# A change to a kernel

A Trainium2 kernel in Tile. Each change is traced through the code before it is run; then its result is given, and at the end why.

## The inputs

From the reference program:

~~~python
D_MODEL = 1024
BATCH = 1
SEQ = 512
DEPTH = 2
D_PLE = 256
D_LRU = 3 * D_MODEL // 4
D_RET = 3 * D_MODEL // 4
D_SGU = D_MODEL // 2
D_MIX = D_LRU + D_RET + D_SGU
LRU_BLOCKS = 8
LRU_BLOCK_DIM = D_LRU // LRU_BLOCKS
CONV_WIDTH = 4
LRU_C = 8.0
RET_HEADS = 6
RET_HEAD_DIM = D_RET // RET_HEADS
RET_CHUNK = 128
ROPE_BASE = 10000.0
SGU_GROUPS = 4
SGU_GROUP_DIM = D_SGU // SGU_GROUPS
SGU_CHUNK = 128
D_IN = 2 * D_LRU + 4 * D_RET + 3 * D_SGU
EPS = 1e-6
kernel_name = "hymba_lru_retention_sgu_trunk"
_first_inputs = setup_inputs
_narrow_inputs = setup_inputs
~~~

The reference program's inputs, by name, type and shape:

~~~text
x: float32 [1, 512, 1024]
p: float32 [2, 1, 512, 256]
positions: int32 [1, 512]
mix_norm: float32 [2, 1024]
w_in: float32 [2, 1024, 6144]
lru_conv_w: float32 [2, 4, 768]
lru_conv_b: float32 [2, 768]
lru_w_a: float32 [2, 8, 96, 96]
lru_b_a: float32 [2, 768]
lru_w_x: float32 [2, 8, 96, 96]
lru_b_x: float32 [2, 768]
lru_lambda: float32 [2, 768]
ret_norm: float32 [2, 768]
sgu_ln_g: float32 [2, 512]
sgu_ln_b: float32 [2, 512]
sgu_w_s: float32 [2, 4, 128, 128]
sgu_b_s: float32 [2, 4, 128]
w_out: float32 [2, 2048, 1024]
ple_norm: float32 [2, 1024]
w_ple_gate: float32 [2, 1024, 1024]
w_ple_proj: float32 [2, 256, 1024]
final_norm: float32 [1024]
~~~

## The kernel

This version passes the check below.

~~~python
from collections import deque
from contextlib import ExitStack
import numpy as np
import concourse.bass as bass
import concourse.tile as tile
from concourse import mybir
from concourse._compat import with_exitstack
F32 = mybir.dt.float32
F32R = mybir.dt.float32r
I32 = mybir.dt.int32
AF = mybir.ActivationFunctionType
ALU = mybir.AluOpType
P = 128
DM, S, DEPTH = 1024, 512, 2
KD = DM // P
NH, DH = 6, 128
D_LRU, D_RET, D_SGU = 768, 768, 512
RET_DECAY = 1.0 - 2.0 ** (-5.0 - np.arange(6))
CHUNK_DECAY = [float(x) for x in RET_DECAY**128]
OFF = {"xl": 0, "gl": 768, "q": 1536, "k": 2304, "v": 3072, "gr": 3840, "u": 4608, "vs": 5120, "gs": 5632}
EPS = 1e-6
LB, NB = 96, 8
LRU_AT = {0: 0, 1: 1, 3: 2}
LRU_GROUPS = [(0, 1, 2), (3, 4, 5), (6, 7)]
RSQRT_MAGIC = 1597463007.0
ROUND = 12582912.0
V_MIX, V_PLE, V_FIN, V_CW, V_CB, V_BA, V_BX, V_LAM, V_RN = 0, 16, 32, 40, 88, 100, 116, 132, 148
V_LG, V_LB, NVEC = 160, 168, 176
LOOK = 4
WARM = 11
def plan():
    out = []
    for l in range(DEPTH):
        out += [(l, "in", OFF["xl"] + P * f, 1024) for f in range(6)]
        for c in range(2):
            out += [(l, "inv", (OFF["vs"] + 256 * c, kh), 1024) for kh in range(2)]
        for c in range(4):
            if c in LRU_AT:
                out += [(l, "lg", LRU_AT[c], 2 * LB * len(LRU_GROUPS[LRU_AT[c]]))]
            out += [(l, "in", OFF["u"] + P * c, 1024), (l, "in", OFF["gs"] + P * c, 1024)]
        for h in range(NH):
            if h % 2 == 0:
                out += [(l, "inv", (OFF["v"] + P * h, kh), 1024) for kh in range(2)]
            if h == 0:
                out += [(l, "osg", f, 1024) for f in range(4)]
            out += [(l, "in", OFF[n] + P * h, 1024) for n in ("k", "q", "gr")]
        out += [(l, "in", OFF["gl"] + P * f, 1024) for f in range(6)]
        for f in range(0, 8, 2):
            out += [(l, "oret", f, 768), (l, "oret", f + 1, 768), (l, "olru", f, 768), (l, "olru", f + 1, 768)]
        out += [(l, "p", 0, 1024)]
        for f in range(8):
            out += [(l, "gate", P * f, 1024)]
            if f % 4 == 0:
                out += [(l, "pp", f // 4, 1024)]
    return out
def rows(chunk):
    return LB if chunk[1] == "lg" else P
SLOTS = [
    {"y": range(0, 16), "xc": list(range(16, 28)) + list(range(36, 40)), "lru": range(16, 28), "sgu": range(28, 36), "ret": range(28, 40), "p": range(32, 36)},
    {"y": range(16, 32), "xc": range(0, 16), "lru": range(0, 12), "sgu": range(32, 40), "ret": list(range(32, 40)) + list(range(12, 16)), "p": range(0, 4)},
    {"y": range(0, 0)},
]
@with_exitstack
def trunk(ctx, tc, a):
    nc = tc.nc
    cp = ctx.enter_context(tc.tile_pool(name="cp", bufs=1))
    wp = ctx.enter_context(tc.tile_pool(name="wp", bufs=4))
    tp = ctx.enter_context(tc.tile_pool(name="tp", bufs=2))
    ps = ctx.enter_context(tc.tile_pool(name="ps", bufs=4, space=bass.MemoryType.PSUM))
    V, SC, G, T = nc.vector, nc.scalar, nc.gpsimd, nc.tensor
    def f32(t):
        return t.bitcast(F32)
    def act_tiles(slots, name):
        t = [cp.tile([P, S], F32R, tag=f"a{s}", name=f"{name}{i}") for i, s in enumerate(slots)]
        return list(zip(t[0::2], t[1::2]))
    chunks = plan()
    offs = np.concatenate([[0], np.cumsum([rows(c) * c[3] for c in chunks])])
    st = {"raw": 0, "cv": 0, "use": 0}
    raws, ready = {}, {}
    def halves(i, n):
        return [slice(0, n // 2), slice(n // 2, n)] if i < 2 else [slice(0, n)]
    def emit_raw():
        i = st["raw"]
        n, m = chunks[i][3], rows(chunks[i])
        r = wp.tile([P, 1024], F32, tag="raw", name=f"raw{i}", bufs=2)
        src = a["wall"][int(offs[i]) : int(offs[i + 1])].rearrange("(p c) -> p c", p=m)
        for c in halves(i, n):
            nc.sync.dma_start(out=r[:m, c], in_=src[:, c])
        raws[i] = r
        st["raw"] += 1
    def emit_cv():
        i = st["cv"]
        l, kind, _, n = chunks[i]
        r = raws.pop(i)
        if kind == "p":
            x = act_tiles(SLOTS[l]["p"], f"p{l}_")
            for k in range(2):
                SC.copy(x[k][0], r[:, S * k : S * k + S])
                V.tensor_sub(x[k][1], r[:, S * k : S * k + S], f32(x[k][0]))
            ready[i] = x
        else:
            hi = wp.tile([P, 1024], F32R, tag="whi", name=f"whi{i}")
            lo = wp.tile([P, 1024], F32R, tag="wlo", name=f"wlo{i}")
            m = rows(chunks[i])
            for c in halves(i, n):
                if i < 2:
                    V.tensor_copy(hi[:m, c], r[:m, c])
                else:
                    SC.copy(hi[:m, c], r[:m, c])
                V.tensor_sub(lo[:m, c], r[:m, c], f32(hi[:m, c]))
            ready[i] = (hi, lo)
        st["cv"] += 1
    def prefetch(upto):
        while st["cv"] < min(upto, len(chunks)):
            while st["raw"] < min(st["cv"] + 2, len(chunks)):
                emit_raw()
            emit_cv()
    def take(l, kind, idx):
        i = st["use"]
        assert chunks[i][:3] == (l, kind, idx), (chunks[i], l, kind, idx)
        prefetch(i + 1)
        st["use"] += 1
        return ready.pop(i)
    bg = deque()
    side = []
    def step(pe, evict=None, look=LOOK, n_bg=3, pre=None):
        prefetch(st["use"] + look)
        pe()
        for e in side:
            e[0] -= 1
        while side and side[0][0] <= 0:
            side.pop(0)[1]()
        for _ in range(min(n_bg, len(bg))):
            bg.popleft()()
        if pre:
            pre()
        if evict:
            evict()
    def drain():
        while bg:
            bg.popleft()()
    def mm3(out, wh, wl, xh, xl, first, last):
        T.matmul(out, wh, xh, start=first, stop=False)
        T.matmul(out, wh, xl, start=False, stop=False)
        T.matmul(out, wl, xh, start=False, stop=last)
    def bank(tag="mm", bufs=4, shape=(P, S), name="acc"):
        return ps.tile(list(shape), F32, tag=tag, name=name, bufs=bufs)
    cst = cp.tile([P, 4], F32, name="cst")
    V.memset(cst[:, 0:1], float(np.float32(np.pi / 2)))
    V.memset(cst[:, 1:2], 1e-34)
    SC.activation(cst[:, 2:3], cst[:, 0:1], AF.Square)
    vec = cp.tile([P, NVEC], F32, name="vec")
    nc.scalar.dma_start(out=vec, in_=a["vecs"])
    hT = cp.tile([P, KD, S], F32, name="hT")
    for d in range(KD):
        nc.sync.dma_start(out=hT[:, d, :], in_=a["xT"][:, d, :])
        if d < 2:
            emit_raw()
    spt = tp.tile([P, S], F32, tag="r0", name="spt", bufs=3)
    lam, *sp_tmp = [spt[:, 2 * NB * i : 2 * NB * i + 2 * NB] for i in range(5)]
    nc.sync.dma_start(out=lam, in_=a["vecs"][:, V_LAM : V_LAM + 2 * NB])
    ident = cp.tile([P, P], F32, name="ident")
    nc.sync.dma_start(out=ident, in_=a["ident"])
    inv = cp.tile([P, 2], F32, name="inv")
    nc.sync.dma_start(out=inv, in_=a["rope_c"])
    retc = cp.tile([P, 3 * NH], F32, name="retc")
    nc.sync.dma_start(out=retc, in_=a["ret_c"])
    posi = tp.tile([P, S], I32, tag="m2", name="posi")
    nc.sync.dma_start(out=posi, in_=a["positions"].partition_broadcast(P))
    ones = cp.tile([P, P], F32, name="ones")
    V.memset(ones, 1.0)
    mask = cp.tile([P, P], F32, name="mask")
    G.affine_select(mask, ones, pattern=[[1, P]], compare_op=ALU.is_ge, fill=0.0, base=0, channel_multiplier=-1)
    onesr = cp.tile([P, P], F32R, name="onesr")
    V.tensor_copy(onesr, ones)
    warm = bank("o", 1, name="warm")
    for _ in range(WARM):
        T.matmul(warm[:, :P], ones, ones, start=True, stop=True)
    def ret_c(i, h):
        return retc[:, NH * i + h : NH * i + h + 1]
    def col(base, i):
        return vec[:, base + i : base + i + 1]
    def rsqrt(v, n):
        y = tp.tile([P, n], F32, tag="rs_y", name="rs_y", bufs=4)
        t = tp.tile([P, n], F32, tag="rs_t", name="rs_t", bufs=4)
        V.tensor_scalar(y.bitcast(I32), v.bitcast(I32), -0.5, RSQRT_MAGIC, op0=ALU.mult, op1=ALU.add)
        for _ in range(3):
            V.tensor_mul(t, y, y)
            V.scalar_tensor_tensor(t, t, -0.5, v, op0=ALU.mult, op1=ALU.mult)
            V.scalar_tensor_tensor(y, t, 1.5, y, op0=ALU.add, op1=ALU.mult)
        return y
    nrm = {}
    def norm_tile(d, wbase, x):
        h = hT[:, d, :]
        if x is not None:
            SC.activation(x[d][0], h, AF.Copy, scale=col(wbase, d))
            V.scalar_tensor_tensor(x[d][1], h, col(wbase, d), f32(x[d][0]), op0=ALU.mult, op1=ALU.subtract)
        norm_square(d, slice(0, S))
    def norm_square(d, c):
        n = c.stop - c.start
        sq = tp.tile([P, S], F32, tag="sq", name=f"sq{d}")
        SC.activation(sq[:, :n], hT[:, d, c], AF.Square)
        if d == 0:
            nrm["acc"] = tp.tile([P, S], F32, tag="nacc", name="nacc", bufs=1)
            nrm["sq0"] = sq
        elif d == 1:
            V.tensor_add(nrm["acc"], nrm["sq0"], sq)
        else:
            if n < S and d == KD - 1:
                nrm["last"] = sq
            else:
                (V if d == KD - 1 else G).tensor_add(nrm["acc"][:, c], nrm["acc"][:, c], sq[:, :n])
    def norm_stat(t0=0, nt=4, diag=True):
        v = tp.tile([P, nt], F32, tag="nv", name="nv")
        if diag:
            pst = bank("st", 1, (P, 4), name="nst")
            for t in range(nt):
                T.matmul(pst[:, t : t + 1], nrm["acc"][:, P * (t0 + t) : P * (t0 + t) + P], ones[:, 0:1], start=True, stop=True)
            V.tensor_scalar(v, pst, 1.0 / DM, EPS, op0=ALU.mult, op1=ALU.add)
        else:
            pst = [bank(tag, 1, (P, 1), name="nst" + tag) for tag in ("st", "o")]
            for t in range(nt):
                T.matmul(pst[t], nrm["acc"][:, P * (t0 + t) : P * (t0 + t) + P], ones[:, 0:1], start=True, stop=False)
            for t in range(nt):
                T.matmul(pst[t], nrm["last"][:, P * t : P * t + P], ones[:, 0:1], start=False, stop=True)
            for t in range(nt):
                V.tensor_scalar(v[:, t : t + 1], pst[t], 1.0 / DM, EPS, op0=ALU.mult, op1=ALU.add)
        r = rsqrt(v, nt)
        if not diag:
            return r
        rh = tp.tile([P, 4], F32R, tag="rh", name="rh")
        rl = tp.tile([P, 4], F32R, tag="rl", name="rl")
        V.tensor_copy(rh, r)
        V.tensor_sub(rl, r, f32(rh))
        nrm["dg"] = [tp.tile([P, S], F32R, tag=t, name="n" + t, bufs=b) for t, b in (("dg", 1), ("sq", 2))]
        for x, dg in zip((rh, rl), nrm["dg"]):
            for t in range(4):
                V.tensor_scalar(dg[:, P * t : P * t + P], ident, f32(x)[:, t : t + 1], None, op0=ALU.mult)
        nrm["r"] = r
    def norm_bcast():
        R = bank("st", 1, name="nR")
        T.matmul(R, onesr, nrm["dg"][0], start=True, stop=False)
        T.matmul(R, onesr, nrm["dg"][1], start=False, stop=True)
        nrm["R"] = tp.tile([P, S], F32, tag="R", name="R", bufs=1)
        SC.copy(nrm["R"], R)
        rn = tp.tile([P, 8], F32, tag="rn", name="rn")
        V.tensor_copy(rn[:, 0:4], nrm["r"])
        V.tensor_mul(rn[:, 4:8], nrm["r"], nrm["r"])
        nrm["rn"] = rn
    def feat_steps(l, y, kinds, evicts, look=LOOK, n_bg=3, mid=None):
        accs = []
        def pe():
            ws = [take(l, *k) for k in kinds]
            for _ in kinds:
                accs.append(bank())
            for k in range(KD):
                for acc, (wh, wl) in zip(accs, ws):
                    mm3(acc, wh[:, P * k : P * k + P], wl[:, P * k : P * k + P], *y[k], k == 0, k == KD - 1)
            if mid:
                mid()
        step(pe, lambda: [e(acc) for e, acc in zip(evicts, accs)], look=look, n_bg=n_bg)
    def tok_steps(l, y, off, evict):
        ws = []
        for th in range(2):
            accs = []
            def pe():
                if not ws:
                    ws.extend([take(l, "inv", (off, 0)), take(l, "inv", (off, 1))])
                acc = bank(shape=(P, 2, 256))
                accs.append(acc)
                for j in range(2):
                    t = slice(P * (2 * th + j), P * (2 * th + j) + P)
                    for k in range(KD):
                        wh, wl = ws[k // 4]
                        c = slice(256 * (k % 4), 256 * (k % 4) + 256)
                        mm3(acc[:, j, :], y[k][0][:, t], y[k][1][:, t], wh[:, c], wl[:, c], k == 0, k == KD - 1)
            step(pe, lambda: evict(th, accs[0]), look=LOOK if th == 0 else LOOK - 2)
    def split_to(x, src, e=None):
        SC.copy(x[0], src)
        (e or V).tensor_sub(x[1], src, f32(x[0]))
    def silu_scaled(acc, name):
        x = tp.tile([P, S], F32, tag="sg", name=f"sx{name}", bufs=3)
        V.tensor_mul(x, acc, nrm["R"])
        g = tp.tile([P, S], F32, tag="sgm", name=f"sg{name}", bufs=1)
        SC.activation(g, x, AF.Sigmoid)
        V.tensor_mul(x, x, g)
        return x
    cosT = cp.tile([P, S], F32, name="cosT")
    sinT = cp.tile([P, S], F32, name="sinT")
    def parts(x, bits, n):
        out = []
        for _ in range(n):
            if x == 0.0:
                break
            e = np.floor(np.log2(x))
            q = 2.0 ** (e - bits + 1)
            h = np.floor(x / q) * q
            out.append(float(h))
            x -= h
        return out
    def rope_tables():
        ang = tp.tile([P, S], F32, tag="m2", name="ang")
        n1 = tp.tile([P, S], F32, tag="r0", name="n1", bufs=3)
        n2 = tp.tile([P, S], F32, tag="r1", name="n2", bufs=3)
        big = 2 * np.pi * 2.0**14
        c1 = parts(big, 9, 7)
        c2 = parts(2 * np.pi, 9, 5)
        def red(n, c):
            return lambda: V.scalar_tensor_tensor(ang, n, -c, ang, op0=ALU.mult, op1=ALU.add)
        def first():
            V.tensor_copy(ang, posi)
            V.tensor_scalar(ang, ang, inv[:, 0:1], None, op0=ALU.mult)
        def rnd(n, m):
            def f():
                V.tensor_scalar(n, ang, float(1.0 / m), ROUND, op0=ALU.mult, op1=ALU.add)
                V.tensor_scalar(n, n, -ROUND, None, op0=ALU.add)
            return f
        def last():
            V.tensor_scalar(ang, ang, float(np.float32(3.1415925)), -float(np.float32(3.1415925)), op0=ALU.min, op1=ALU.max)
            SC.activation(sinT, ang, AF.Sin, scale=inv[:, 1:2])
            SC.activation(n1, ang, AF.Abs)
            SC.activation(cosT, n1, AF.Sin, scale=-1.0, bias=cst[:, 0:1])
        low = [red(n1, c) for c in c1[2:]], [red(n2, c) for c in c2[1:]]
        ops = [first, rnd(n1, big), red(n1, c1[0]), red(n1, c1[1]), rnd(n2, 2 * np.pi), red(n2, c2[0])]
        for i in range(max(len(low[0]), len(low[1]))):
            ops += [x[i] for x in low if i < len(x)]
        ops.append(last)
        return ops
    sp4 = cp.tile([P, 2 * NB], F32, name="sp4")
    spm8 = cp.tile([P, 2 * NB], F32, name="spm8")
    def softplus():
        e, d, s, q = sp_tmp
        V.tensor_scalar(d, lam, -1.0, None, op0=ALU.mult)
        V.tensor_tensor(e, lam, d, op=ALU.max)
        SC.activation(e, e, AF.Exp, scale=-1.0)
        V.tensor_scalar(s, e, 2.0, None, op0=ALU.add)
        V.reciprocal(s, s)
        V.tensor_mul(s, s, e)
        V.tensor_mul(q, s, s)
        V.tensor_scalar(e, q, 1.0 / 17, 1.0 / 15, op0=ALU.mult, op1=ALU.add)
        for k in (13, 11, 9, 7, 5, 3, 1):
            V.tensor_mul(e, e, q)
            V.tensor_scalar(e, e, 1.0 / k, None, op0=ALU.add)
        V.tensor_mul(e, e, s)
        V.tensor_scalar(d, d, 0.0, None, op0=ALU.max)
        V.scalar_tensor_tensor(d, e, 2.0, d, op0=ALU.mult, op1=ALU.add)
        V.tensor_scalar(sp4, d, 4.0, None, op0=ALU.mult)
        V.tensor_scalar(spm8, d, -8.0, None, op0=ALU.mult)
    y = act_tiles(SLOTS[0]["y"], "y0_")
    norm_tile(0, V_MIX, y)
    prefetch(1)
    for d in range(1, KD):
        norm_tile(d, V_MIX, y)
    def norm_finish():
        norm_stat()
        norm_bcast()
    for l in range(DEPTH):
        U = cp.tile([LB, NB, S], F32, tag="U", name="U")
        xc = act_tiles(SLOTS[l]["xc"], f"xc{l}_")
        def blocks(c):
            at = P * c
            while at < P * c + P:
                b, r = divmod(at, LB)
                n = min(LB - r, P * c + P - at)
                yield b, r, at - P * c, n
                at += n
        def conv(c):
            def f(acc):
                u = tp.tile([P, S], F32, tag="r1", name=f"xcv{c}", bufs=3)
                xs = tp.tile([P, S], F32, tag="sg", name=f"xs{c}", bufs=3)
                V.tensor_mul(xs, acc, nrm["R"])
                SC.activation(u, xs, AF.Identity, scale=col(V_CW, l * 24 + 18 + c), bias=col(V_CB, l * 6 + c))
                for j in range(1, 4):
                    V.scalar_tensor_tensor(u[:, j:], xs[:, : S - j], col(V_CW, l * 24 + 6 * (3 - j) + c), u[:, j:], op0=ALU.mult, op1=ALU.add)
                for b, r, r0, n in blocks(c):
                    nc.scalar.dma_start(out=U[r : r + n, b, :], in_=u[r0 : r0 + n, :])
                for b in range(NB):
                    if P * c < LB * b + LB <= P * c + P:
                        def sp(b=b):
                            SC.copy(xc[b][0][:LB], U[:, b, :])
                            V.tensor_sub(xc[b][1][:LB], U[:, b, :], f32(xc[b][0])[:LB])
                        bg.append(sp)
            return f
        feat_steps(l, y, [("in", 0), ("in", P)], [conv(0), conv(1)], mid=norm_finish)
        for c in range(2, 6):
            feat_steps(l, y, [("in", P * c)], [conv(c)])
            if l == 0 and c == 3:
                softplus()
                bg.extend(rope_tables())
        rn = nrm["rn"]
        bs = cp.tile([P, 512], F32, tag="qk", name="bs")
        ws = cp.tile([P, 4, P], F32, tag="qq", name="ws")
        bt = cp.tile([P, 512], F32, tag="qt", name="bt")
        nc.sync.dma_start(out=bs, in_=a["sgu_b_s"][l].partition_broadcast(P))
        nc.sync.dma_start(out=ws, in_=a["wsT"][l])
        G.affine_select(ws, ws, pattern=[[0, 4], [1, P]], compare_op=ALU.is_ge, fill=0.0, base=0, channel_multiplier=-1)
        vs = [tp.tile([P, 4, 256], F32, tag="v4", name=f"vs{c}") for c in range(2)]
        bst = tp.tile([P, 4, 2, 6], F32, tag="bst", name="bst", bufs=1)
        mv = tp.tile([P, 4, 2], F32, tag="mv", name="mv", bufs=1)
        def vs_evict(c):
            def f(th, acc):
                SC.copy(vs[c][:, 2 * th : 2 * th + 2, :], acc)
                def stats():
                    for j in range(2):
                        V.bn_stats(bst[:, 2 * th + j, c, :], vs[c][:, 2 * th + j, :])
                bg.append(stats)
            return f
        def ln_apply():
            for t in range(4):
                V.bn_aggr(mv[:, t, :], bst[:, t, :, :])
            vv = tp.tile([P, 4], F32, tag="nv", name="lnv")
            V.tensor_mul(vv, mv[:, :, 1], rn[:, 4:8])
            V.tensor_scalar(vv, vv, EPS, None, op0=ALU.add)
            r = rsqrt(vv, 4)
            V.tensor_mul(r, r, rn[:, 0:4])
            for c in range(2):
                for t in range(4):
                    V.tensor_scalar(vs[c][:, t, :], vs[c][:, t, :], mv[:, t, 0:1], r[:, t : t + 1], op0=ALU.subtract, op1=ALU.mult)
        def bias_rows():
            rs = bank("o", 1, name="rs")
            T.matmul(rs, ones, ws.rearrange("p a b -> p (a b)"), start=True, stop=True)
            for c in range(4):
                g = slice(P * c, P * c + P)
                V.scalar_tensor_tensor(bt[:, g], rs[:, g], col(V_LB, 4 * l + c), bs[:, g], op0=ALU.mult, op1=ALU.add)
        def lru_group(g):
            rts, Ts, sTs, wsg = {}, {}, {}, []
            grp = LRU_GROUPS[g]
            def gate_step(gate, b):
                accs = []
                def pe():
                    if not wsg:
                        wsg.extend(take(l, "lg", g))
                    acc = (bank("sc", 2) if gate else bank())[:LB]
                    accs.append(acc)
                    c = LB * (gate * len(grp) + b - grp[0])
                    mm3(acc, wsg[0][:LB, c : c + LB], wsg[1][:LB, c : c + LB], xc[b][0][:LB], xc[b][1][:LB], True, True)
                def ev():
                    t = tp.tile([P, S], F32, tag=f"r{gate}", name=f"rg{gate}{b}", bufs=3)[:LB]
                    SC.activation(t, accs[0], AF.Sigmoid, bias=col(V_BA if gate == 0 else V_BX, l * NB + b)[:LB])
                    if gate == 0:
                        rts[b] = t
                    else:
                        V.tensor_mul(U[:, b, :], U[:, b, :], t)
                step(pe, ev, look=LOOK if (gate == 0 and b == grp[0]) else LOOK - 1, n_bg=1)
            for b in grp:
                for gate in range(2):
                    gate_step(gate, b)
            def tanh_exp():
                for b in grp:
                    Ts[b] = tp.tile([P, S], F32, tag="r1", name=f"lT{b}", bufs=3)[:LB]
                    SC.activation(Ts[b], rts[b], AF.Tanh, scale=sp4[:LB, l * NB + b : l * NB + b + 1])
                for b in grp:
                    SC.activation(rts[b], rts[b], AF.Exp, scale=spm8[:LB, l * NB + b : l * NB + b + 1])
            def sqrts():
                for o, b in enumerate(grp):
                    sTs[b] = tp.tile([P, S], F32, tag="sq" if o < 2 else "dg", name=f"sT{b}", bufs=2 if o < 2 else 1)[:LB]
                    SC.activation(sTs[b], Ts[b], AF.Sqrt, bias=cst[:LB, 1:2])
            def recur(b):
                def f():
                    u, A = U[:, b, :], rts[b]
                    V.scalar_tensor_tensor(A, A, 1.0, Ts[b], op0=ALU.add, op1=ALU.mult)
                    V.tensor_scalar(A, A, -1.0, 1.0, op0=ALU.mult, op1=ALU.add)
                    V.scalar_tensor_tensor(Ts[b], A, 1.0, sTs[b], op0=ALU.add, op1=ALU.mult)
                    V.tensor_mul(u, u, Ts[b])
                    V.tensor_tensor_scan(u, A, u, 0.0, op0=ALU.mult, op1=ALU.add)
                return f
            bg.extend([tanh_exp, sqrts] + [recur(b) for b in grp])
        for c in range(2):
            tok_steps(l, y, OFF["vs"] + 256 * c, vs_evict(c))
        bg.append(ln_apply)
        drain()
        bias_rows()
        sm = act_tiles(SLOTS[l]["sgu"], f"sm{l}_")
        for c in range(4):
            hold = {}
            def mix():
                mx = bank("o", 1, (P, 4, P), name="mx")
                for n in range(4):
                    T.matmul(mx[:, n, :], vs[c // 2][:, n, P * (c % 2) : P * (c % 2) + P], ws[:, c, :], start=True, stop=True)
                m1 = tp.tile([P, 4, P], F32, tag="nacc", name=f"m1_{c}", bufs=1)
                b = bt[:, P * c : P * c + P].unsqueeze(1).to_broadcast([P, 4, P])
                V.scalar_tensor_tensor(m1, mx, col(V_LG, 4 * l + c), b, op0=ALU.mult, op1=ALU.add)
                m1 = m1.rearrange("p a b -> p (a b)")
                V.tensor_mul(m1, m1, nrm["R"])
                hold["m1"] = m1
            def u_ev(acc):
                hold["m2"] = tp.tile([P, S], F32, tag="m2", name=f"m2_{c}")
                V.tensor_mul(hold["m2"], hold["m1"], acc)
            def g_ev(acc):
                sg = silu_scaled(acc, f"s{c}")
                m2 = hold["m2"]
                def fin(c=c):
                    V.tensor_mul(m2, m2, sg)
                    split_to(sm[c], m2)
                bg.append(fin)
            if c in LRU_AT:
                drain()
                lru_group(LRU_AT[c])
            feat_steps(l, y, [("in", OFF["u"] + P * c)], [u_ev], mid=mix)
            feat_steps(l, y, [("in", OFF["gs"] + P * c)], [g_ev])
        def sgu_out():
            for f in range(4):
                accs = []
                def pe():
                    wh, wl = take(l, "osg", f)
                    for j in range(2):
                        acc = bank()
                        accs.append(acc)
                        for k in range(4):
                            c = slice(256 * k + P * j, 256 * k + P * j + P)
                            mm3(acc, wh[:, c], wl[:, c], *sm[k], k == 0, k == 3)
                def ev():
                    for j in range(2):
                        d = 2 * f + j
                        V.tensor_add(hT[:, d, :], hT[:, d, :], accs[j])
                step(pe, ev)
        rm = None
        v4 = None
        for h in range(NH):
            if h % 2 == 0:
                v4 = tp.tile([P, 4, 256], F32, tag="v4", name=f"v{h}")
                tok_steps(l, y, OFF["v"] + P * h, lambda th, acc: SC.copy(v4[:, 2 * th : 2 * th + 2, :], acc))
            if h == 0:
                drain()
                sgu_out()
                rm = act_tiles(SLOTS[l]["ret"], f"rm{l}_")
            hd = {}
            def rope_ev(nm):
                def f(acc):
                    t = cp.tile([P, S], F32, tag="qt", name=f"rt{nm}{h}")
                    o = cp.tile([P, S], F32, tag="q" + nm, name=f"{nm}{h}")
                    V.tensor_mul(t[0:64, :], acc[64:128, :], sinT[64:128, :])
                    V.tensor_mul(t[64:128, :], acc[0:64, :], sinT[0:64, :])
                    V.tensor_mul(o, acc, cosT)
                    V.tensor_add(o, o, t)
                    hd[nm] = o
                return f
            def g_ev(acc):
                hd["sg"] = silu_scaled(acc, f"r{h}")
            feat_steps(l, y, [("in", OFF["k"] + P * h)], [rope_ev("k")])
            feat_steps(l, y, [("in", OFF["q"] + P * h)], [rope_ev("q")])
            def scores(h=h, hd=hd):
                k, q = hd["k"], hd["q"]
                kf = tp.tile([P, 8], F32, tag="kf", name=f"kf{h}")
                V.tensor_scalar(kf[:, 0:4], rn[:, 4:8], ret_c(0, h), None, op0=ALU.mult)
                V.tensor_scalar(kf[:, 4:8], rn[:, 4:8], ret_c(1, h), None, op0=ALU.mult)
                b = bank("sc", 2, (P, 4, P), name="sc")
                t = bank("sc", 2, (P, 4, P), name="kt")
                s = tp.tile([P, 4, P], F32, tag="r1", name=f"s{h}", bufs=3)
                kn = tp.tile([P, 4, P], F32, tag="r0", name=f"kn{h}", bufs=3)
                for n in range(3):
                    T.transpose(t[:, n, :], k[:, P * n : P * n + P], ident)
                for n in range(4):
                    c = slice(P * n, P * n + P)
                    T.matmul(b[:, n, :], k[:, c], q[:, c], start=True, stop=True)
                for n in range(3):
                    SC.activation(kn[:, n, :], t[:, n, :], AF.Copy, scale=kf[:, 4 + n : 5 + n])
                for n in range(4):
                    V.scalar_tensor_tensor(s[:, n, :], b[:, n, :], kf[:, n : n + 1], mask, op0=ALU.mult, op1=ALU.mult)
                hd["s"], hd["kn"] = s, kn
            def states(h=h, hd=hd, v4=v4):
                e = slice(P * (h % 2), P * (h % 2) + P)
                kv = bank("st", 1, (P, 4, P), name="kv")
                st_ = tp.tile([P, 4, P], F32, tag="r1", name=f"st{h}", bufs=3)
                for n in range(3):
                    T.matmul(kv[:, n, :], hd["kn"][:, n, :], v4[:, n, e], start=True, stop=True)
                for n in range(3):
                    if n == 0:
                        V.tensor_copy(st_[:, 0, :], kv[:, 0, :])
                    else:
                        V.scalar_tensor_tensor(st_[:, n, :], st_[:, n - 1, :], CHUNK_DECAY[h], kv[:, n, :], op0=ALU.mult, op1=ALU.add)
                hd["st"] = st_
            def omm(h=h, hd=hd, v4=v4):
                o = bank("o", 1, name="o")
                e = slice(P * (h % 2), P * (h % 2) + P)
                for n in range(4):
                    c = slice(P * n, P * n + P)
                    T.matmul(o[:, c], hd["s"][:, n, :], v4[:, n, e], start=True, stop=n == 0)
                    if n:
                        T.matmul(o[:, c], hd["q"][:, c], hd["st"][:, n - 1, :], start=False, stop=True)
                of = tp.tile([P, 8], F32, tag="of", name=f"of{h}")
                V.tensor_scalar(of[:, 0:4], rn[:, 0:4], ret_c(2, h), None, op0=ALU.mult)
                V.tensor_mul(of[:, 4:8], of[:, 0:4], of[:, 0:4])
                oq = cp.tile([P, 4, P], F32, tag="qt", name="oq")
                SC.activation(oq.rearrange("p a b -> p (a b)"), o, AF.Square)
                v = tp.tile([P, 4], F32, tag="nv", name="ov")
                V.reduce_sum(v, oq, axis=mybir.AxisListType.X)
                V.scalar_tensor_tensor(v, v, 1.0 / DH, of[:, 4:8], op0=ALU.mult, op1=ALU.mult)
                V.tensor_scalar(v, v, EPS, None, op0=ALU.add)
                r = rsqrt(v, 4)
                V.tensor_mul(r, r, of[:, 0:4])
                ob = tp.tile([P, S], F32, tag="sq", name="ob")
                for t in range(4):
                    SC.activation(ob[:, P * t : P * t + P], o[:, P * t : P * t + P], AF.Copy, scale=r[:, t : t + 1])
                hd["ob"] = ob
            def otr(h=h, hd=hd):
                oT = bank("o", 1, name="oT")
                for t in range(4):
                    c = slice(P * t, P * t + P)
                    T.transpose(oT[:, c], hd["ob"][:, c], ident)
                m = tp.tile([P, S], F32, tag="m2", name=f"rm{h}")
                V.scalar_tensor_tensor(m, oT, col(V_RN, l * 6 + h), hd["sg"], op0=ALU.mult, op1=ALU.mult)
                split_to(rm[h], m)
            feat_steps(l, y, [("in", OFF["gr"] + P * h)], [g_ev])
            side.extend([[1, scores], [2, states], [3, omm], [5, otr]])
            side.sort(key=lambda e: e[0])
        ml = act_tiles(SLOTS[l]["lru"], f"ml{l}_")
        for c in range(6):
            hc = tp.tile([P, S], F32, tag="r0", name=f"hc{c}", bufs=3)
            for b, r, r0, n in blocks(c):
                nc.scalar.dma_start(out=hc[r0 : r0 + n, :], in_=U[r : r + n, b, :])
            def gl_ev(acc):
                sg = silu_scaled(acc, f"l{c}")
                V.tensor_mul(hc, hc, sg)
                split_to(ml[c], hc)
            feat_steps(l, y, [("in", OFF["gl"] + P * c)], [gl_ev])
        z = act_tiles(SLOTS[l]["y"], f"z{l}_")
        for f in range(0, 8, 2):
            accs = {}
            for kind, x, first in (("oret", rm, True), ("olru", ml, False)):
                for j in range(2):
                    def pe():
                        wh, wl = take(l, kind, f + j)
                        if first:
                            accs[j] = bank()
                        for k in range(6):
                            c = slice(P * k, P * k + P)
                            mm3(accs[j], wh[:, c], wl[:, c], *x[k], first and k == 0, not first and k == 5)
                    def ev():
                        if not first:
                            d = f + j
                            V.tensor_add(hT[:, d, :], hT[:, d, :], accs[j])
                            norm_tile(d, V_PLE + 8 * l, z)
                    step(pe, ev)
        last = l == DEPTH - 1
        y = None if last else act_tiles(SLOTS[l + 1]["y"], f"y{l + 1}_")
        x = take(l, "p", 0)
        wpp = None
        tails = [(f, slice(0, S)) for f in range(KD)]
        if last:
            tails = tails[:6] + [(f, slice(256 * c, 256 * c + 256)) for c in range(2) for f in (6, 7)]
        wg, fins = {}, []
        for f, tk in tails:
            n = tk.stop - tk.start
            accs = []
            def pe(f=f, tk=tk, n=n, accs=accs):
                nonlocal wpp
                if f not in wg:
                    wg[f] = take(l, "gate", P * f)
                if f % 4 == 0:
                    wpp = take(l, "pp", f // 4)
                acc, b = bank(), bank("sc", 2, name=f"pp{f}")
                accs.extend([acc[:, :n], b[:, :n]])
                wh, wl = wg[f]
                for k in range(KD):
                    c = slice(P * k, P * k + P)
                    mm3(acc[:, :n], wh[:, c], wl[:, c], z[k][0][:, tk], z[k][1][:, tk], k == 0, k == KD - 1)
                for k in range(2):
                    c = slice(S * k + P * (f % 4), S * k + P * (f % 4) + P)
                    mm3(b[:, :n], wpp[0][:, c], wpp[1][:, c], x[k][0][:, tk], x[k][1][:, tk], k == 0, k == 1)
                if f == 1:
                    norm_finish()
            def ev(f=f, tk=tk, n=n, accs=accs):
                g = tp.tile([P, S], F32, tag="sg", name=f"pg_{f}", bufs=3)[:, :n]
                h = hT[:, f, tk]
                V.tensor_mul(g, accs[0], nrm["R"][:, tk])
                SC.activation(g, g, AF.Sigmoid)
                V.tensor_mul(g, g, accs[1])
                V.tensor_add(h, h, g)
                if last:
                    norm_square(f, tk)
                else:
                    norm_tile(f, V_MIX + 8 * (l + 1), y)
            if f == 0:
                first_ev = ev
            step(pe, None if f == 0 else ev, pre=first_ev if f == 1 else None)
            if last and f == KD - 1:
                fins.append((tk.start // P, norm_stat(tk.start // P, 2, False)))
    wd = [cp.tile([P, 4, P], F32, tag=t, name=f"wd{t}") for t in ("qk", "qq")]
    for d in range(KD):
        V.tensor_scalar(wd[d // 4][:, d % 4, :], ident, col(V_FIN, d), None, op0=ALU.mult)
    for t0, r in fins:
        for t in range(2):
            tok = slice(P * (t0 + t), P * (t0 + t) + P)
            for half in range(2):
                acc = bank()
                for d in range(4):
                    T.matmul(acc[:, P * d : P * d + P], hT[:, 4 * half + d, tok], wd[half][:, d, :], start=True, stop=True)
                o = cp.tile([P, S], F32, tag=f"a{32 + 2 * (t0 + t) + half}", name=f"o{t0}{t}{half}")
                if half == 0 or t0 == 0:
                    SC.activation(o, acc, AF.Copy, scale=r[:, t : t + 1])
                else:
                    V.tensor_scalar(o, acc, r[:, t : t + 1], None, op0=ALU.mult)
                (nc.sync if half == 0 else nc.scalar).dma_start(out=a["out"][tok, S * half : S * half + S], in_=o)
def layout(inp):
    f = np.float32
    w_in, w_out = inp["w_in"], inp["w_out"]
    p = np.ascontiguousarray(inp["p"][:, 0].transpose(0, 2, 1)).reshape(DEPTH, 2, P, S)
    def kt(w, r0, n, f0, nf):
        return w[r0 : r0 + n * P, f0 : f0 + nf].reshape(n, P, nf).transpose(1, 0, 2)
    arrs = []
    for l, kind, idx, n in plan():
        if kind == "p":
            x = p[l].transpose(1, 0, 2)
        elif kind == "pp":
            x = kt(inp["w_ple_proj"][l], 0, 2, 512 * idx, 512)
        elif kind == "in":
            x = kt(w_in[l], 0, 8, idx, P)
        elif kind == "inv":
            x = kt(w_in[l], 512 * idx[1], 4, idx[0], 256)
        elif kind == "lg":
            b = LRU_GROUPS[idx]
            x = np.concatenate([inp[w][l, b[0] : b[-1] + 1].transpose(1, 0, 2).reshape(LB, -1) for w in ("lru_w_a", "lru_w_x")], 1)
        elif kind == "osg":
            x = kt(w_out[l], 1536, 4, 256 * idx, 256)
        elif kind == "oret":
            x = kt(w_out[l], 768, 6, P * idx, P)
        elif kind == "olru":
            x = kt(w_out[l], 0, 6, P * idx, P)
        else:
            x = kt(inp["w_ple_gate"][l], 0, 8, idx, P)
        assert x.size == rows((l, kind)) * n
        arrs.append(x.reshape(-1))
    def cols(v):
        return v.reshape(-1, P).T
    def cols96(v):
        return np.concatenate([v.reshape(-1, LB).T, np.zeros((P - LB, v.size // LB), f)])
    vecs = np.concatenate([(cols96 if k in ("lru_b_a", "lru_b_x", "lru_lambda") else cols)(inp[k]) for k in ("mix_norm", "ple_norm", "final_norm", "lru_conv_w", "lru_conv_b", "lru_b_a", "lru_b_x", "lru_lambda", "ret_norm", "sgu_ln_g", "sgu_ln_b")], 1)
    assert vecs.shape == (P, NVEC)
    half = DH // 2
    invf = (f(10000.0) ** (-np.arange(half, dtype=f) / f(half))).astype(f)
    sgn = np.concatenate([np.ones(half, f), -np.ones(half, f)])
    g, at = RET_DECAY[None, :], np.arange(P)[:, None]
    ret_c = np.concatenate([g ** -(at + 1.0) * DH**-0.5, g ** (P - 1.0 - at) * DH**-0.5, g ** (at + 1.0)], 1)
    return {
        "wall": np.concatenate(arrs),
        "xT": np.ascontiguousarray(inp["x"][0].T.reshape(KD, P, S).transpose(1, 0, 2)),
        "vecs": np.ascontiguousarray(vecs),
        "positions": np.ascontiguousarray(inp["positions"][0]),
        "rope_c": np.stack([np.concatenate([invf, invf]), sgn], 1),
        "ident": np.eye(P, dtype=f),
        "ret_c": ret_c.astype(f),
        "sgu_b_s": np.ascontiguousarray(inp["sgu_b_s"].reshape(DEPTH, 512)),
        "wsT": np.ascontiguousarray(inp["sgu_w_s"].transpose(0, 3, 1, 2)),
    }
def kernel(**inputs):
    import concourse.bacc as _bacc
    from concourse.bass_utils import run_bass_kernel_spmd as _run
    nc = _bacc.Bacc("TRN2", target_bir_lowering=False, num_devices=1)
    arrays = layout({k: np.asarray(v) for k, v in inputs.items()})
    aps = {n: nc.dram_tensor(f"in_{n}", x.shape, mybir.dt.from_np(x.dtype), kind="ExternalInput").ap() for n, x in arrays.items()}
    aps["out"] = nc.dram_tensor("out_dram", (S, DM), F32, kind="ExternalOutput").ap()
    with tile.TileContext(nc) as tc:
        trunk(tc, aps)
    r = _run(nc, [{f"in_{n}": x for n, x in arrays.items()}], core_ids=[0])
    return r.results[0]["out_dram"].reshape(1, S, DM)
~~~

## The check

Each version is built for the chip and then run in the instruction-level simulator with its race detector on. The run must end, and the outputs must be finite and agree with the reference within bounds. A version can fail by a data race, a semaphore race, a deadlock, NaN or inf, wrong values, a read of memory that it has not written, or a refusal by the build. The simulator fills memory that was never written with NaN and refuses most reads of bytes that still belong to an earlier tile. Tile gives a tile its slot at its first write; tiles of one tag take their slots in the order in which the code first writes them, while other ready work may be reordered; a deadlock over slots is found when the kernel is built.

## Change 1, to the kernel above

~~~diff
--- before.py
+++ after.py
@@ -213,10 +213,17 @@
     def norm_stat(t0=0, nt=4, diag=True):
         v = tp.tile([P, nt], F32, tag="nv", name="nv")
         if diag:
-            pst = bank("st", 1, (P, 4), name="nst")
-            for t in range(nt):
-                T.matmul(pst[:, t : t + 1], nrm["acc"][:, P * (t0 + t) : P * (t0 + t) + P], ones[:, 0:1], start=True, stop=True)
-            V.tensor_scalar(v, pst, 1.0 / DM, EPS, op0=ALU.mult, op1=ALU.add)
+            ah = tp.tile([P, S], F32R, tag="m2", name="nacch")
+            al = tp.tile([P, S], F32R, tag="m2", name="naccl")
+            split_to((ah, al), nrm["acc"])
+            pst = bank("st", 1, (P, 4, P), name="nst")
+            sums = pst.rearrange("p a b -> p (a b)")
+            T.matmul(sums, onesr, ah, start=True, stop=False)
+            T.matmul(sums, onesr, al, start=False, stop=True)
+            own = tp.tile([P, 4, P], F32, tag="sq", name="nown")
+            V.tensor_mul(own, pst, ident.unsqueeze(1).to_broadcast([P, 4, P]))
+            V.reduce_sum(v, own, axis=mybir.AxisListType.X)
+            V.tensor_scalar(v, v, 1.0 / DM, EPS, op0=ALU.mult, op1=ALU.add)
         else:
             pst = [bank(tag, 1, (P, 1), name="nst" + tag) for tag in ("st", "o")]
             for t in range(nt):
~~~

### Trace

1. The diff has one hunk, inside the `if diag:` arm of `norm_stat`.
- Removed: a `(P, 4)` PSUM tile of tag "st" and four one-column fp32 matmuls of `nrm["acc"]` against `ones[:, 0:1]`.
- Added: `ah` and `al`, `[P, 512]` F32R, pool `tp`, tag "m2" (default `bufs=2`), filled by `split_to((ah, al), nrm["acc"])`.
- Added: `pst` of shape `(P, 4, P)` in the one-buffer "st" bank, flattened view `sums`, and two accumulating matmuls with `onesr`.
- Added: `own`, `[P, 4, P]` F32, tag "sq" (two slots), a masked multiply by `ident`, and a `reduce_sum` into `v`.
- Altered: the scale-and-EPS step now reads `v` in place. The `else` arm is untouched.

2. Names and definition order. `split_to` is defined further down in `trunk` than `norm_stat`. Is it bound when called? The only diag callers go through `norm_finish`, first run as `mid=norm_finish` in the layer loop, after `def split_to`. `onesr` and `ident` are made in the preamble, written by `V.tensor_copy(onesr, ones)` and the `ident` DMA. This closes.

3. The mathematics. With `onesr` stationary, `sums[p, 128t+j]` is the sum over partitions of `acc[:, 128t+j]`, the same on every row p. Multiplying by `ident` broadcast over t keeps only j = p, and the reduction along the last axis gives `v[p, t]`, the sum for token 128t+p. The removed matmul had token j of block t as its output row, so it gave the same quantity. The hi plus lo split recovers the value to well beyond one rounded F32R factor. Values are right wherever the code runs.

4. Operand legality. `V.tensor_mul(own, pst, ident...)` has one PSUM tensor input and one SBUF input; the Trainium skill limits a VectorE instruction to one tensor input from PSUM, so this is within the rule. The output is fp32 in SBUF. `sums` is 512 fp32, exactly one 2 KiB bank. Both matmul operands are F32R. The pair uses `start=True, stop=False` then `start=False, stop=True` over the same full bank, so the second adds where the first set the bits. PSUM totals: mm 4, sc 2, st 1, o 1, which is eight banks as before. `reduce_sum` from `[P, 4, P]` to `[P, 4]` matches `v`, since nt is 4.

5. Tag "sq". Before the first norm, `sq0` to `sq7` rotate through two slots; their readers are the `tensor_add` calls into `nacc`, all written before `norm_stat`. `own` takes a slot after those release. Next on the tag comes `nrm["dg"][1]`, with `own` released at its `reduce_sum`. The chain from `own` to `v` to `rsqrt` to the dg tiles never needs a third slot. This closes.

6. Tag "m2". The first writes on this tag in code order must be listed.
- `posi`: `posi = tp.tile([P, S], I32, tag="m2", name="posi")`, written by `nc.sync.dma_start(out=posi, ...)` in the preamble. It takes the first of two slots.
- `nacch`: written by `SC.copy(x[0], src)` in layer 0's first `norm_stat`. It takes the second slot.
- `naccl`: written by `V.tensor_sub(x[1], src, f32(x[0]))` immediately after.
- `ang`: created by `rope_tables()`, written by `V.tensor_copy(ang, posi)` in `first`.
In the passing code the order was `posi` then `ang`, two tiles in two slots, which explains why two sufficed.

7. Is `posi` already dead when `naccl` asks for a slot? Its only reader is `V.tensor_copy(ang, posi)`. That is queued by `bg.extend(rope_tables())` under `if l == 0 and c == 3`. The first `norm_stat` is called earlier, in `feat_steps(l, y, [("in", 0), ("in", P)], [conv(0), conv(1)], mid=norm_finish)`, before the loop `for c in range(2, 6)`. So at `naccl` the reader of `posi` lies still ahead in program order, and `posi` cannot be released, because a tile's release depends on all its accessors.

8. Could `naccl` take `nacch`'s slot instead? The instruction that first writes `naccl` reads `f32(x[0])`, which is `nacch`; moreover `T.matmul(sums, onesr, ah, ...)` reads it. `nacch` cannot be released before that `tensor_sub` has run. So that slot is unavailable to it.

9. Could the scheduler run the reader of `posi` early to free its slot? `V.tensor_copy(ang, posi)` is itself the first write of `ang`, on the same tag. `ang` comes after `naccl` in the tag's order, so it cannot get a slot first. Even apart from that order, both slots are occupied by `posi` and `nacch`: `posi` is an input of the very copy that would free it, and `nacch` awaits the `tensor_sub` into `naccl`. The cycle is:
- `naccl` needs the slot of `posi`;
- `posi` is released only after `tensor_copy(ang, posi)`;
- `ang` needs a slot after `naccl`, with none free;
- `nacch` is released only after the write of `naccl`.
Reordering other ready work touches none of these edges. The failure is a slot deadlock, found while the kernel is built.

10. A correction to a possible escape: if `nacch` could be scheduled after `ang`, it could take the slot of `posi`. Tiles of one tag are first written in code order, so `nacch` and `naccl` precede `ang`; the escape is closed.

11. Layer 1's diag call occurs at `if f == 1: norm_finish()` in layer 0's tail. By then the "m2" users are `m2_c` and `rm{h}`, whose readers all come earlier in the text through `split_to`. Two slots would be enough there, so only the first call is at fault.

12. Weighing. The arithmetic, engines, banks and the "sq" rotation all hold. The "m2" tag needs three simultaneously live tiles (`posi`, `nacch`, `naccl`) in two slots, and the only reader that ends `posi` sits behind the request. This holds on every schedule and precedes any simulation. The forecast is a deadlock over slots at build.

Verdict before the run: it deadlocks (chance of passing: 3 in 100).

### Result

The version deadlocked.

~~~text
DeadlockException: Deadlock detected!
Tile naccl_271 (needed by I-273, InstTensorTensor from kernel.py::287) is waiting for a slot of tag 'm2' of pool 'tp' (bufs=2); all of that tag's slots are held by nacch_270, posi_96.
Tile acc_463 (needed by I-464, InstMatmult from kernel.py::143) is waiting for a slot of tag 'mm' of pool 'ps' (bufs=4); all of that tag's slots are held by acc_219, acc_220, acc_345, acc_389.
Tile whi8_505 (needed by I-507, InstTensorCopy from kernel.py::109) is waiting for a slot of tag 'whi' of pool 'wp' (bufs=4); all of that tag's slots are held by whi4_335, whi5_341, whi6_385, whi7_459.
Tile raw10_557 (needed by I-558, InstDMACopy from kernel.py::88) is waiting for a slot of tag 'raw' of pool 'wp' (bufs=2); all of that tag's slots are held by raw8_457, raw9_503.
If the tiles on a line above must be live at the same time, raise bufs= for their tag or give some of them another tag.
  line 760, in kernel: with tile.TileContext(nc) as tc:
~~~

## Trying a fix

Step 9 found this cycle: `naccl_271` waits on "m2" (`bufs=2`) behind `nacch_270` and `posi_96`. The stalled `mm`, `whi` and `raw` tiles queue behind the unfinished norm. The split needs slots without `posi`; SBUF is nearly full, so existing tag "r1" serves.

~~~diff
--- before.py
+++ after.py
@@ -214,6 +214,6 @@
         v = tp.tile([P, nt], F32, tag="nv", name="nv")
         if diag:
-            ah = tp.tile([P, S], F32R, tag="m2", name="nacch")
-            al = tp.tile([P, S], F32R, tag="m2", name="naccl")
+            ah = tp.tile([P, S], F32R, tag="r1", name="nacch", bufs=3)
+            al = tp.tile([P, S], F32R, tag="r1", name="naccl", bufs=3)
             split_to((ah, al), nrm["acc"])
             pst = bank("st", 1, (P, 4, P), name="nst")
~~~

"r1" has three 2 KiB slots and is untouched at the first norm; at every later diag call the text has already placed all readers of its `s`, `st_`, `n2`, `lT` and `u` tiles. Two tiles fit, and both end at the `sums` matmuls, before the next `u`. "m2" returns to its passing order and SBUF does not grow. The remaining risk is a fault in the new reduction, hidden until now because nothing was simulated. Chance of passing: 92 in 100.

The patched version passed the check.

The run confirms that `ah` and `al` fit on "r1" and that the new reduction gives passing values; it was not run on a chip. The list of "r1" tiles before the run leaves out the gate tiles `rg1`, made with `tag=f"r{gate}"`; their reader, the multiply into `U`, is also placed before every later diag call. The patch cures the fault and keeps the whole split. It gives up no overlap that the code shows: the first `u` on "r1" already depends on `nrm["R"]`, which comes after both `sums` matmuls. Tag "v4", idle at the diag calls, is another place, not run.

## Why change 1 failed

The check's text gives the rule: tiles of one tag are first written in code order. A tile whose reader first writes a later tile of its tag therefore holds its slot against all tiles between them. Before the change nothing stood between `posi` and `ang`, so two slots were enough; later "m2" tiles come after `ang` in that order.

On a chip. The build stops while the instructions are being ordered, so no program exists and nothing reaches a chip.

The trace in hindsight. Steps 6 to 9 decided it and hold.

Step 11 is false where it says "Layer 1's diag call occurs at `if f == 1: norm_finish()` in layer 0's tail." That is layer 0's second call, for its PLE norm. Layer 1 has two calls of its own, one by `mid=norm_finish` and one in its own tail, so there are four. Its list of "m2" users also leaves out `ang`, `nacch` and `naccl`. The conclusion survives, since `posi` is held only at the first call.

The patched version passed, so the operands, the "sq" rotation and the values are settled for the check.

To carry over. When a change adds tiles to an existing tag, list that tag's tiles by first write and find each one's last reader, including readers queued for later as `rope_tables` is. If any reader of an earlier tile first writes a later tile of the same tag, or has to wait for one, the tiles in between have one slot fewer.
